# A change to a kernel

A Trainium2 kernel in Tile for eight cores. Each change is traced through the code before it is run; then its result is given, and at the end why.

## The inputs

From the reference program:

~~~python
D_MODEL = 1024
BATCH = 1
SEQ = 2048
DEPTH = 1
D_MIX = D_MODEL
D_LRU = D_MIX // 2
LRU_HEADS = 8
LRU_HEAD_DIM = D_LRU // LRU_HEADS
LRU_CONV = 4
LRU_C = 8.0
D_POOL = D_MIX - D_LRU
POOL_WINDOWS = (2, 4, 8, 16)
POOL_GROUPS = len(POOL_WINDOWS)
POOL_GROUP_DIM = D_POOL // POOL_GROUPS
D_IN = 2 * D_LRU + D_POOL
D_FF = 3 * D_MODEL
FFN_CONV = 3
D_PLE = 256
EPS = 1e-6
kernel_name = 'hybrid_rglru_pool_block'
_drawn_inputs = setup_float32
def setup_float32(seed: int = 0) -> dict:
    key = jax.random.key(0)
    ks = jax.random.split(key, 26)
    f32 = jnp.float32
    def nrm(k, shape, fan_in):
        return jax.random.normal(k, shape, f32) * (fan_in ** -0.5)
    def gain(k, shape):
        return 1.0 + 0.05 * jax.random.normal(k, shape, f32)
    def small(k, shape):
        return 0.02 * jax.random.normal(k, shape, f32)
    a_target = jax.random.uniform(ks[9], (DEPTH, D_LRU), f32, 0.9, 0.999)
    base = a_target ** (1.0 / LRU_C)
    lam = jnp.log(base) - jnp.log1p(-base)
    return {
        'x': jax.random.normal(ks[0], (BATCH, SEQ, D_MODEL), f32),
        'p': jax.random.normal(ks[1], (DEPTH, BATCH, SEQ, D_PLE), f32),
        'g_mix': gain(ks[2], (DEPTH, D_MODEL)),
        'w_in': nrm(ks[3], (DEPTH, D_MODEL, D_IN), D_MODEL),
        'w_conv_lru': nrm(ks[4], (DEPTH, LRU_CONV, D_LRU), LRU_CONV),
        'b_conv_lru': small(ks[5], (DEPTH, D_LRU)),
        'w_a': nrm(ks[6], (DEPTH, LRU_HEADS, LRU_HEAD_DIM, LRU_HEAD_DIM), LRU_HEAD_DIM),
        'b_a': small(ks[7], (DEPTH, D_LRU)),
        'w_x': nrm(ks[8], (DEPTH, LRU_HEADS, LRU_HEAD_DIM, LRU_HEAD_DIM), LRU_HEAD_DIM),
        'b_x': small(ks[10], (DEPTH, D_LRU)),
        'lam': lam,
        'w_pool': nrm(ks[11], (DEPTH, POOL_GROUPS, POOL_GROUP_DIM, POOL_GROUP_DIM), POOL_GROUP_DIM),
        'b_pool': small(ks[12], (DEPTH, D_POOL)),
        'pool_scale': gain(ks[13], (DEPTH, D_POOL)),
        'w_out': nrm(ks[14], (DEPTH, D_MIX, D_MODEL), D_MIX),
        'g_ffn': gain(ks[15], (DEPTH, D_MODEL)),
        'w_up': nrm(ks[16], (DEPTH, D_MODEL, 2 * D_FF), D_MODEL),
        'w_conv_ffn': nrm(ks[17], (DEPTH, FFN_CONV, 2 * D_FF), FFN_CONV),
        'b_conv_ffn': small(ks[18], (DEPTH, 2 * D_FF)),
        'w_down': nrm(ks[19], (DEPTH, D_FF, D_MODEL), D_FF),
        'g_ple': gain(ks[20], (DEPTH, D_MODEL)),
        'w_ple_gate': nrm(ks[21], (DEPTH, D_MODEL, D_MODEL), D_MODEL),
        'b_ple_gate': small(ks[22], (DEPTH, D_MODEL)),
        'w_ple_proj': nrm(ks[23], (DEPTH, D_PLE, D_MODEL), D_PLE),
        'g_final': gain(ks[24], (D_MODEL,)),
    }
def setup_float32(seed=0):
    import zlib
    import numpy as np
    out = dict(_drawn_inputs(seed))
    spreads = {}
    factors = {'b_a': 36.713,
     'b_x': 28.019,
     'b_pool': 4.837,
     'b_conv_ffn': 4.577,
     'g_ple': 8.0,
     'b_ple_gate': 47.963}
    for name, (base, spread) in spreads.items():
        noise = np.random.default_rng([zlib.crc32(name.encode()), seed]).standard_normal(out[name].shape)
        drawn = base * np.exp(spread * noise) if base else spread * noise
        out[name] = __import__('jax').numpy.asarray(drawn.astype(out[name].dtype))
    for name, factor in factors.items():
        out[name] = (out[name] * factor).astype(out[name].dtype)
    return out
def setup_inputs():
    return {k: jnp.asarray(v).astype(jnp.bfloat16) for k, v in setup_float32(0).items()}
~~~

## The kernel

This version passes the check below.

~~~python
from contextlib import ExitStack
import numpy as np
from concourse import bass, mybir
from concourse.libnrt import (PhysicalAddress, get_dma_mask_from_physical,
                              logical_to_physical_core_id)
from concourse.masks import make_identity
AF = mybir.ActivationFunctionType
ALU = mybir.AluOpType
F32 = mybir.dt.float32
BF16 = mybir.dt.bfloat16
ET = mybir.EngineType
ALL = ("core_a", "core_b", "hbm")
P = 128
D = 1024
T = 256
HF = 2
J = T + HF
HX = 18
NX = T + HX
W = 512
KD = D // P
FF = 3072
NP = FF // P
EPS = 1e-6
GROUPS = [list(range(8))]
WINDOWS = (2, 4, 8, 16)
def input_shard_spec():
    return {"p": (None, None, ALL, None)}
def _core_tables():
    t = np.zeros((8, 64 + 64 + 80), np.float32)
    for c in range(8):
        t[c, 0] = 1.0 if c > 0 else 0.0
        m = np.array([1.0 if r < c else 0.0 for r in range(8)], np.float32)
        t[c, 8:40] = np.tile(m, 4)
        t[c, 40:72] = np.tile(1.0 - m, 4)
        for g, w in enumerate(WINDOWS):
            for j in range(HX):
                tok = c * T - HF + j
                t[c, 80 + g * HX + j] = w / min(max(tok, 0) + 1, w)
    return t
def kernel(tc, ins, outs):
    nc = tc.nc
    out = outs[0]
    x = ins["x"]
    act = nc.scalar.activation
    dve = nc.vector
    pool = nc.gpsimd
    mm = nc.tensor.matmul
    pid = nc.sync.partition_id()
    tab_np = _core_tables()
    NT = tab_np.shape[1]
    tab_d = nc.inline_tensor(tab_np, name="core_tab")
    with ExitStack() as es:
        cst = es.enter_context(tc.sbuf_pool(name="cst", bufs=1))
        wp = es.enter_context(tc.sbuf_pool(name="wp", bufs=7))
        wd = es.enter_context(tc.sbuf_pool(name="wd", bufs=6))
        es.enter_context(tc.manual_schedule(engines={ET.PE, ET.SP}))
        ps = es.enter_context(tc.psum_pool(name="ps", bufs=8))
        front = ExitStack()
        front.enter_context(tc.manual_schedule(engines={ET.Activation, ET.DVE, ET.Pool}))
        def bank(name, dt=F32):
            return ps.tile([P, W if dt == F32 else 2 * W], dt, name=name, tag="bk")
        def wchunk(src2d, c, name, parts=1):
            t = wp.tile([P, KD, W], BF16, name=name, tag="w")
            n = W // parts
            for h in range(parts):
                nc.sync.dma_start(
                    out=t[:, :, h * n:(h + 1) * n],
                    in_=src2d[:, c * W + h * n:c * W + (h + 1) * n].rearrange("(k p) f -> p k f", p=P))
            return t
        xo = cst.tile([P, 2, D], BF16, name="xo")
        xh = cst.tile([P, D], BF16, name="xh")
        tab = cst.tile([P, NT], F32, name="tab")
        wab = cst.tile([P, 2, 4, P], BF16, name="wab")
        stA = cst.tile([P, P], BF16, name="stA")
        stB = cst.tile([P, P], BF16, name="stB")
        warm = cst.tile([P, W], BF16, name="warm")
        eps = cst.tile([P, 1], F32, name="eps")
        dve.memset(eps[:], EPS)
        dum = cst.tile([P, 1], F32, name="dum")
        act(dum[:], eps[:], AF.Exp)
        dve.memset(warm[:], 0.0)
        dve.memset(stA[:], 0.0)
        dve.memset(xh[:], 0.0)
        dve.memset(wab[:], 0.0)
        ident = cst.tile([P, P], BF16, name="ident")
        make_identity(nc, ident[:])
        every = cst.tile([P, 8, 8], F32, name="every")
        exch = ExitStack()
        xcc = exch.enter_context(tc.collective(replica_groups=GROUPS, shared_outs=[every[:]], sems=1))
        for a in range(2):
            nc.sync.dma_start(out=xo[:, a, :], in_=x[0, bass.ds(pid * T + a * P, P), :])
        hoff = (pid + 7) % 8 * T + (T - HX)
        nc.sync.dma_start(out=xh[:HX], in_=x[0, bass.ds(hoff, HX), :])
        w_in = ins["w_in"][0]
        nc.sync.dma_start(
            out=tab[:], in_=tab_d[bass.ds(pid, 1), :].partition_broadcast(P))
        w_lru = wchunk(w_in, 0, "w_lru", 2)
        def rows_of(names, t):
            r, at = 0, {}
            for k, eng in names:
                ap = ins[k][0]
                ap = ap.rearrange("k c -> (k c)") if len(ap.shape) == 2 else ap
                m = ap.shape[0] // P
                eng.dma_start(out=t[r:r + m, :], in_=ap.rearrange("(r c) -> r c", c=P))
                at[k] = r
                r += m
            return at, r
        stL = cst.tile([4, P], BF16, name="stL")
        nc.scalar.dma_start(out=stL[:], in_=ins["lam"][0].rearrange("(r c) -> r c", c=P))
        atA, nA = rows_of((("g_mix", nc.scalar), ("w_conv_lru", nc.scalar), ("b_conv_lru", pool),
                           ("b_a", pool), ("b_x", pool)), stA)
        for q, nm in enumerate(("w_a", "w_x")):
            wv = ins[nm][0].rearrange("(c two) i j -> two i c j", two=2)
            for h in range(2):
                pool.dma_start(out=wab[h * 64:(h + 1) * 64, q, :, h * 64:(h + 1) * 64], in_=wv[h])
        mhalf = cst.tile([P, 2], F32, name="mhalf")
        dve.memset(mhalf[:], -0.5)
        mean1 = cst.tile([P, P], BF16, name="mean1")
        dve.memset(mean1[:], 1.0 / D)
        wps = bank("wps")
        for i in range(8):
            mm(wps[:], warm[:, :P], warm[:], start=True, stop=True)
        w_pl = wchunk(w_in, 2, "w_pl")
        atB, nB = rows_of([(k, nc.sync) for k in ("b_pool", "pool_scale", "g_ffn", "g_ple")], stB)
        wpool = cst.tile([P, 4, P], BF16, name="wpool")
        nc.sync.dma_start(out=wpool[:], in_=ins["w_pool"][0].rearrange("g c d -> c g d"))
        w_gt = wchunk(w_in, 1, "w_gt")
        w_out = [wchunk(ins["w_out"][0], c, f"w_out{c}") for c in (0, 1)]
        stf = cst.tile([96, 2, P], BF16, name="stf")
        wcf = ins["w_conv_ffn"][0].rearrange("k (r c) -> (k r) c", c=P)
        nc.sync.dma_start(out=stf[0:96, 0, :], in_=wcf[0:96])
        nc.sync.dma_start(out=stf[0:48, 1, :], in_=wcf[96:144])
        nc.sync.dma_start(out=stf[48:96, 1, :], in_=ins["b_conv_ffn"][0].rearrange("(r c) -> r c", c=P))
        ptok = cst.tile([P, 2, 256], BF16, name="ptok")
        wproj = cst.tile([P, 2, D], BF16, name="wproj")
        def transpose_cols(src, n, name):
            pst = bank("pst", BF16)
            nc.tensor.transpose(pst[:, :n], src, ident[:n, :n])
            t = cst.tile([P, n], F32, name=name)
            dve.tensor_copy(t[:], pst[:, :n])
            return t
        mxs = ExitStack()
        mx = mxs.enter_context(tc.sbuf_pool(name="mx", bufs=1))
        stat = cst.tile([P, 8], F32, name="stat")
        lamT = transpose_cols(stL[:], 4, "lamT")
        for i in range(9):
            mm(wps[:], warm[:, :P], warm[:], start=True, stop=True)
        sm = cst.tile([P, 24, 4], F32, name="sm")
        lam = lamT[:]
        ab, e, d2, s, s2, q, sp, s4 = (sm[:, i, :] for i in range(8))
        dve.tensor_scalar(sp, lam, -1.0, 0.0, ALU.mult, ALU.max)
        act(ab, lam, AF.Abs)
        act(e, ab, AF.Exp, scale=-1.0)
        soft = [lambda: dve.tensor_scalar(d2, e, 2.0, None, ALU.add),
                lambda: dve.reciprocal(d2, d2),
                lambda: dve.tensor_tensor(s, e, d2, ALU.mult),
                lambda: dve.tensor_tensor(s2, s, s, ALU.mult),
                lambda: dve.tensor_scalar(q, s2, 1.0 / 13, None, ALU.mult)]
        for c_ in (11, 9, 7, 5, 3):
            soft.append(lambda c_=c_: dve.scalar_tensor_tensor(q, q, 1.0 / c_, s2, ALU.add, ALU.mult))
        soft += [lambda: dve.scalar_tensor_tensor(q, q, 1.0, s, ALU.add, ALU.mult),
                 lambda: dve.scalar_tensor_tensor(sp, q, 2.0, sp, ALU.mult, ALU.add),
                 lambda: dve.tensor_scalar(s4, sp, 4.0, None, ALU.mult)]
        junk = mx.tile([P, D], BF16, name="junk")
        junk2 = mx.tile([P, D], BF16, name="junk2", tag="j2")
        act(junk[:], xo[:, 0, :], AF.Square, scale=1.0 / 32, accum_out=stat[:, 0:1])
        dve.scalar_tensor_tensor(junk2[:], xo[:, 1, :], 1.0 / D, xo[:, 1, :], ALU.mult, ALU.mult,
                                 accum_out=stat[:, 1:2])
        act(junk[:, :W], xh[:, :W], AF.Square, scale=1.0 / 32, accum_out=stat[:, 2:3])
        dve.scalar_tensor_tensor(junk2[:, W:], xh[:, W:], 1.0 / D, xh[:, W:], ALU.mult, ALU.mult,
                                 accum_out=stat[:, 3:4])
        for f in soft[:5]:
            f()
        dgr = mx.tile([P, 3, P], BF16, name="dgr")
        pool.tensor_scalar(stat[:, 4:6], stat[:, 0:2], EPS, 1.0, ALU.add, ALU.mult)
        pool.tensor_tensor(stat[:, 4:6], stat[:, 4:6], mhalf[:], ALU.pow)
        pool.tensor_scalar(stat[:, 6:7], stat[:, 2:3], stat[:, 3:4], EPS, ALU.add, ALU.add)
        pool.tensor_tensor(stat[:, 6:7], stat[:, 6:7], mhalf[:, 0:1], ALU.pow)
        colA = transpose_cols(stA[:], P, "colA")
        def ca_(nm, i=0, n=1):
            return colA[:, atA[nm] + i:atA[nm] + i + n]
        for a in range(2):
            dve.tensor_scalar(dgr[:, a, :], ident[:], stat[:, 4 + a:5 + a], None, ALU.mult)
        dve.tensor_scalar(dgr[:, 2, :HX], ident[:, :HX], stat[:, 6:7], tab[:, 0:1], ALU.mult, ALU.mult)
        for f in soft[5:]:
            f()
        uT = mx.tile([P, KD, NX], BF16, name="uT", tag="uT")
        for k in range(KD):
            pt_ = bank("ptr")
            sl = slice(k * P, (k + 1) * P)
            mm(pt_[:, HX:HX + P], xo[:, 0, sl], dgr[:, 0, :], start=True, stop=True, skip_group_check=True)
            mm(pt_[:, HX + P:NX], xo[:, 1, sl], dgr[:, 1, :], start=False, stop=True, skip_group_check=True)
            mm(pt_[:, 0:HX], xh[:, sl], dgr[:, 2, :HX], start=False, stop=True, skip_group_check=True)
            if k % 2:
                dve.tensor_scalar(uT[:, k, :], pt_[:, :NX], ca_("g_mix", k), None, ALU.mult)
            else:
                act(uT[:, k, :], pt_[:, :NX], AF.Identity, scale=ca_("g_mix", k))
        half = cst.tile([P, 28], F32, name="half")
        pool.tensor_scalar(half[:], colA[:, atA["w_conv_lru"]:atA["w_conv_lru"] + 28], 0.5, 1.0, ALU.mult, ALU.mult)
        def hc(nm, i):
            o = atA[nm] - atA["w_conv_lru"] + i
            return half[:, o:o + 1]
        def inproj(w, c, lo, name):
            z = bank(name)
            for k in range(KD):
                mm(z[:, :NX - lo], w[:, k, c * P:(c + 1) * P], uT[:, k, lo:],
                   start=(k == 0), stop=(k == KD - 1))
            return z
        LZ = HX - HF - 3
        NL = NX - LZ
        NZ = NX - 1
        xc = mx.tile([P, 4, J], F32, name="xc")
        xcb = mx.tile([P, 4, J], BF16, name="xcb")
        tg = mx.tile([P, 4, 2, J], F32, name="tg")
        vv = mx.tile([P, 4, J], F32, name="vv")
        vs = mx.tile([P, 4], F32, name="vs")
        av = mx.tile([P, 4, J], F32, name="av")
        a2 = mx.tile([P, 4, J], F32, name="a2")
        tt = mx.tile([P, 4, J], F32, name="tt", tag="tt")
        hh = mx.tile([P, 4, J], F32, name="hh")
        pp = mx.tile([P, 4, J], F32, name="pp")
        zp = mx.tile([P, 4, NZ], BF16, name="zp")
        yT = mx.tile([P, KD, J], BF16, name="yT")
        mine = mx.tile([P, 4, 2], F32, name="mine")
        zero = mx.tile([P, J], F32, name="zero")
        wpa = cst.tile([P, 3, 4, P], BF16, name="wpa")
        pool.memset(zero[:], 0.0)
        def conv_act(c, z):
            act(xc[:, c, :], z[:, 3:3 + J], AF.Identity, scale=hc("w_conv_lru", 12 + c),
                bias=hc("b_conv_lru", c))
        def conv(*steps):
            for c, k in steps:
                dve.scalar_tensor_tensor(xcb[:, c, :] if k == 2 else xc[:, c, :], zs[c][:, k:k + J],
                                         hc("w_conv_lru", 4 * k + c), xc[:, c, :], ALU.mult, ALU.add)
        def mask_xc(pr):
            m = pr_(xcb, pr)[:, :, 0:HF]
            dve.tensor_scalar(m, m, tab[:, 0:1], None, ALU.mult)
        def gate(c):
            for q_, nm in enumerate(("b_a", "b_x")):
                g = bank("g")
                mm(g[:, :J], wab[:, q_, c, :], xcb[:, c, :], start=True, stop=True)
                act(tg[:, c, q_, :], g[:, :J], AF.Tanh, bias=hc(nm, c))
        def vcol(c):
            dve.scalar_tensor_tensor(vv[:, c, :], tg[:, c, 0, :], 1.0, s4[:, c:c + 1].to_broadcast([P, J]),
                                     ALU.add, ALU.mult, accum_out=vs[:, c:c + 1])
        def pr_(t, pr):
            return t[:, 2 * pr:2 * pr + 2, :]
        def gx(pr):
            return tg[:, 2 * pr:2 * pr + 2, 1, :]
        def pool_in(g):
            z = inproj(w_pl, g, 1, "zp")
            if g == 3:
                return z
            act(zp[:, g, :], z[:, :NZ], AF.Identity)
        l1 = mx.tile([P, 4, NZ], BF16, name="l1", tag="l1")
        l2 = mx.tile([P, 3, NZ], BF16, name="l2", tag="l2")
        def pool_sums(pr):
            sl = slice(2 * pr, 2 * pr + 2)
            pool.tensor_tensor(l1[:, sl, 1:], zp[:, sl, 1:], zp[:, sl, :NZ - 1], ALU.add)
            lo = max(2 * pr, 1)
            pool.tensor_tensor(l2[:, lo - 1:2 * pr + 1, 3:], l1[:, lo:2 * pr + 2, 3:],
                               l1[:, lo:2 * pr + 2, 1:NZ - 2], ALU.add)
        zs = [inproj(w_lru, c, LZ, "zl") for c in range(4)]
        for g, w in enumerate(WINDOWS):
            pool.tensor_scalar(wpa[:, 0, g, :], wpool[:, g, :], 1.0 / w, 1.0, ALU.mult, ALU.mult)
            pool.tensor_scalar(wpa[:, 1, g, :], wpool[:, g, :], -1.0, 1.0, ALU.mult, ALU.mult)
        for c in range(3):
            conv_act(c, zs[c])
        conv((0, 0), (0, 1), (1, 0), (0, 2), (1, 1))
        gate(0)
        conv((2, 0), (1, 2), (2, 1))
        conv_act(3, zs[3])
        pool_in(0)
        vcol(0)
        gate(1)
        conv((3, 0), (2, 2), (3, 1))
        vcol(1)
        conv((3, 2),)
        mask_xc(0)
        pool_in(1)
        pool_sums(0)
        gate(2)
        act(pr_(tt, 0), pr_(vv, 0), AF.Tanh)
        act(pr_(a2, 0), pr_(vv, 0), AF.Exp, scale=-2.0)
        dve.scalar_tensor_tensor(gx(0), gx(0), 1.0, pr_(xcb, 0), ALU.add, ALU.mult)
        gate(3)
        vcol(2)
        vcol(3)
        pool_in(2)
        zp3 = pool_in(3)
        act(pr_(tt, 1), pr_(vv, 1), AF.Tanh)
        act(pr_(a2, 1), pr_(vv, 1), AF.Exp, scale=-2.0)
        dve.scalar_tensor_tensor(pr_(tt, 0), pr_(a2, 0), 1.0, pr_(tt, 0), ALU.add, ALU.mult)
        mask_xc(1)
        dve.tensor_tensor(vs[:], vs[:], vv[:, :, T], ALU.subtract)
        dve.scalar_tensor_tensor(gx(1), gx(1), 1.0, pr_(xcb, 1), ALU.add, ALU.mult)
        dve.tensor_tensor(vs[:], vs[:], vv[:, :, T + 1], ALU.subtract)
        dve.scalar_tensor_tensor(pr_(tt, 1), pr_(a2, 1), 1.0, pr_(tt, 1), ALU.add, ALU.mult)
        dve.tensor_copy(zp[:, 3, :], zp3[:, :NZ])
        act(mine[:, :, 0], vs[:], AF.Exp, scale=-1.0)
        act(pr_(tt, 0), pr_(tt, 0), AF.Sqrt)
        act(pr_(av, 0), pr_(a2, 0), AF.Sqrt)
        act(pr_(tt, 1), pr_(tt, 1), AF.Sqrt)
        act(pr_(av, 1), pr_(a2, 1), AF.Sqrt)
        pool_sums(1)
        NS = NZ - J + HX
        o = NZ - J
        l3 = mx.tile([P, 2, NS], F32, name="l3")
        l4 = mx.tile([P, NS], F32, name="l4")
        sbc = mx.tile([P, 4, HX], BF16, name="sbc")
        pool.tensor_tensor(l3[:, :, 7:], l2[:, 1:3, 7:NS], l2[:, 1:3, 3:NS - 4], ALU.add)
        pool.tensor_tensor(l4[:, 15:], l3[:, 1, 15:], l3[:, 1, 7:NS - 8], ALU.add)
        for g, src in enumerate((l1[:, 0], l2[:, 0], l3[:, 0], l4)):
            pool.tensor_tensor(sbc[:, g, :], src[:, o:NS], tab[:, 80 + g * HX:80 + (g + 1) * HX], ALU.mult)
        def p_scan(c):
            dve.tensor_tensor_scan(pp[:, c, :], av[:, c, :], zero[:], 1.0, ALU.mult, ALU.add)
        for pr in range(2):
            dve.tensor_tensor(gx(pr), pr_(tt, pr), gx(pr), ALU.mult)
            for c in (2 * pr, 2 * pr + 1):
                dve.tensor_tensor_scan(hh[:, c, :], av[:, c, :], tg[:, c, 1, :], 0.0, ALU.mult, ALU.add)
        dve.tensor_copy(mine[:, :, 1], hh[:, :, T - 1])
        (recv,) = xcc.sems
        xcc.remote_dma_broadcast_einops(
            every[:], mine[:].rearrange("p a b -> p (a b)"), remote_sem=recv,
            repeat="R p f -> S p R f")
        xcc.wait_inc(recv, 16, acquire=[every[:]])
        exch.close()
        zg = [inproj(w_gt, c, HX - HF, "zg") for c in range(4)]
        colB = transpose_cols(stB[:nB], nB, "colB")
        cf0 = transpose_cols(stf[:, 0, :], 96, "cf0")
        cf1 = transpose_cols(stf[:, 1, :], 96, "cf1")
        def cb_(nm, i=0, n=1):
            return colB[:, atB[nm] + i:atB[nm] + i + n]
        bps = sm[:, 12, :]
        dve.tensor_tensor(bps, cb_("b_pool", 0, 4), cb_("pool_scale", 0, 4), ALU.mult)
        p_scan(0)
        p_scan(1)
        gg = mx.tile([P, 4, J], F32, name="gg", tag="tt")
        for c in range(4):
            act(gg[:, c, :], zg[c][:, :J], AF.Gelu_apprx_tanh)
        for g in range(4):
            yp = bank("yp")
            src = l1[:, 0] if g == 0 else l2[:, g - 1]
            mm(yp[:, :J], wpa[:, 1, g, :], zp[:, g, o:], start=True, stop=False, skip_group_check=True)
            for sft in range(0, WINDOWS[g], 4):
                mm(yp[:, HX:J], wpa[:, 0, g, :], src[:, o + HX - sft:NZ - sft], start=False,
                   stop=False, skip_group_check=True)
            mm(yp[:, 0:HX], wpa[:, 0, g, :], sbc[:, g, :], start=False, stop=True, skip_group_check=True)
            act(yT[:, 4 + g, :], yp[:, :J], AF.Identity, scale=cb_("pool_scale", g), bias=bps[:, g:g + 1])
        nc.scalar.preload_act_table_set("natural_log_exp_and_others")
        for c in range(4):
            if c > 1:
                p_scan(c)
            dve.tensor_tensor(pp[:, c, :], pp[:, c, :], gg[:, c, :], ALU.mult)
            pool.tensor_tensor(hh[:, c, :], hh[:, c, :], gg[:, c, :], ALU.mult)
        ca = mx.tile([P, 4, 8], F32, name="ca")
        ch = mx.tile([P, 4, 8], F32, name="ch")
        co = mx.tile([P, 4, 8], F32, name="co")
        ev = every[:].rearrange("p r (c t) -> p t c r", t=2)
        flat = lambda t: t.rearrange("p c r -> p (c r)")
        mk = tab[:, 8:40].rearrange("p (c r) -> p c r", r=8)
        dve.tensor_tensor(ca[:], ev[:, 0], mk, ALU.mult)
        dve.tensor_tensor(ch[:], ev[:, 1], mk, ALU.mult)
        dve.tensor_tensor(flat(ca[:]), flat(ca[:]), tab[:, 40:72], ALU.add)
        dve.memset(ca[:, :, 0:1], 0.0)
        dve.tensor_tensor_scan(flat(co[:]), flat(ca[:]), flat(ch[:]), 0.0, ALU.mult, ALU.add)
        for c in range(4):
            dve.scalar_tensor_tensor(yT[:, c, :], pp[:, c, :], co[:, c, 7:8], hh[:, c, :],
                                     ALU.mult, ALU.add)
        hT = cst.tile([P, KD, J], BF16, name="hT")
        vT = cst.tile([P, KD, J], BF16, name="vT")
        hg = mx.tile([P, KD, J], BF16, name="hg", tag="uT")
        sq = mx.tile([P, KD, J], BF16, name="sq", tag="dgc")
        hps = []
        def wo(d, k):
            return w_out[d // 4][:, k, (d % 4) * P:(d % 4 + 1) * P]
        for d in range(KD):
            hp = bank("hp")
            hps.append(hp)
            sl = slice(d * P, (d + 1) * P)
            for k in range(4):
                mm(hp[:, :J], wo(d, 4 + k), yT[:, 4 + k, :], start=(k == 0), stop=False,
                   skip_group_check=True)
            mm(hp[:, 0:HF], xh[:, sl], ident[:, HX - HF:HX], start=False, stop=False,
               skip_group_check=True)
            for a in range(2):
                mm(hp[:, HF + a * P:HF + (a + 1) * P], xo[:, a, sl], ident[:], start=False, stop=False,
                   skip_group_check=True)
        for d in range(KD):
            hp = hps[d]
            for k in range(4):
                mm(hp[:, :J], wo(d, k), yT[:, k, :], start=False, stop=(k == 3), skip_group_check=True)
            act(sq[:, d, :], hp[:, :J], AF.Square)
            if d % 2:
                act(hT[:, d, :], hp[:, :J], AF.Identity)
            else:
                dve.tensor_copy(hT[:, d, :], hp[:, :J])
            if d >= 1:
                e_ = pool if d - 1 in (0, 2, 4) else dve
                e_.tensor_scalar(hg[:, d - 1, :], hT[:, d - 1, :], cb_("g_ffn", d - 1), 1.0, ALU.mult, ALU.mult)
        dve.tensor_scalar(hg[:, 7, :], hT[:, 7, :], cb_("g_ffn", 7), 1.0, ALU.mult, ALU.mult)
        dve.tensor_scalar(hg[:, :, 0:HF], hg[:, :, 0:HF], tab[:, 0:1], None, ALU.mult)
        ss = bank("ss")
        for d in range(KD):
            mm(ss[:, :J], mean1[:], sq[:, d, :], start=(d == 0), stop=(d == KD - 1))
        rf = mx.tile([P, J], F32, name="rf")
        rs = mx.tile([P, J], BF16, name="rs")
        act(rf[:], ss[:, :J], AF.Ln, bias=eps[:])
        act(rs[:], rf[:], AF.Exp, scale=-0.5)
        nc.scalar.preload_act_table(AF.Gelu_apprx_tanh)
        for d in range(KD):
            dve.tensor_tensor(vT[:, d, :], hg[:, d, :], rs[:], ALU.mult)
        front.close()
        def tap(k, i):
            r = k * 48 + i
            return (cf0 if r < 96 else cf1)[:, r % 96:r % 96 + 1]
        def fbias(i):
            return cf1[:, 48 + i:49 + i]
        mxs.close()
        fp = es.enter_context(tc.sbuf_pool(name="fp", bufs=1, reuse_waits="tile"))
        hF = fp.tile([P, NP, T], BF16, name="hF")
        w_up, w_down = ins["w_up"][0], ins["w_down"][0]
        bg_bc = cst.tile([P, D], BF16, name="bg_bc")
        gf_bc = cst.tile([P, D], BF16, name="gf_bc")
        acc = {}
        for a in range(2):
            acc[a] = [bank("acc"), bank("acc")]
            for d in range(KD):
                mm(acc[a][d // 4][:, (d % 4) * P:(d % 4 + 1) * P],
                   hT[:, d, HF + a * P:HF + (a + 1) * P], ident[:],
                   start=(d % 4 == 0), stop=False, skip_group_check=True)
        def gate_loads(t):
            dve.tensor_copy(t[:, 0, 0:8], every[:, 0, :])
        def down(a, i, lo, n):
            mm(acc[a][lo // W][:, lo % W:lo % W + n], hF[:, i, a * P:(a + 1) * P],
               wdn[i // 4][:, i % 4, lo:lo + n], start=False, stop=(i == NP - 1), skip_group_check=True)
        wdn, wple, og = [], [], []
        pT = fp.tile([P, 2, T], BF16, name="pT")
        proj = cst.tile([P, 2, D], BF16, name="proj")
        def proj_part(j):
            if j == 0:
                ptb = bank("ptb", BF16)
                for k in range(2):
                    for a in range(2):
                        nc.tensor.transpose(ptb[:, k * T + a * P:k * T + (a + 1) * P],
                                            ptok[:, a, k * P:(k + 1) * P], ident[:])
                dve.tensor_copy(pT[:].rearrange("p k t -> p (k t)"), ptb[:, :2 * T])
                return
            a, n = (j - 1) // 2, (j - 1) % 2
            pj = bank("pj")
            for k in range(2):
                mm(pj[:], pT[:, k, a * P:(a + 1) * P], wproj[:, k, n * W:(n + 1) * W],
                   start=(k == 0), stop=(k == 1))
            act(proj[:, a, n * W:(n + 1) * W], pj[:], AF.Identity, scale=0.5)
        LAG = 2
        for i in range(NP):
            if i % 4 == 0:
                wg = wchunk(w_up, i // 4, "wg")
                wv_ = wchunk(w_up, 6 + i // 4, "wv")
                t = wd.tile([P, 4, D], BF16, name="wdn", tag="wdn")
                if i == 0:
                    gate_loads(t)
                nc.sync.dma_start(out=t[:], in_=w_down[i * P:(i + 4) * P, :].rearrange(
                    "(k p) f -> p k f", p=P))
                wdn.append(t)
                if i == 0:
                    nc.sync.dma_start(out=ptok[:], in_=ins["p"][0, 0].rearrange("(a q) c -> q a c", q=P))
                    nc.sync.dma_start(out=wproj[:], in_=ins["w_ple_proj"][0].rearrange("(k q) f -> q k f", q=P))
            cs = slice((i % 4) * P, (i % 4 + 1) * P)
            tl = []
            for half, w in enumerate((wg, wv_)):
                u = bank("u")
                for k in range(KD):
                    mm(u[:, :J], w[:, k, cs], vT[:, k, :], start=(k == 0), stop=(k == KD - 1))
                ti = half * NP + i
                t = fp.tile([P, T], F32, name="t", tag=f"t{half}", bufs=3)
                act(t[:], u[:, 2:2 + T], AF.Identity, scale=tap(2, ti), bias=fbias(ti))
                for k in (1, 0):
                    dve.scalar_tensor_tensor(t[:], u[:, k:k + T], tap(k, ti), t[:], ALU.mult, ALU.add)
                tl.append(t)
            act(tl[0][:], tl[0][:], AF.Gelu_apprx_tanh)
            dve.tensor_tensor(hF[:, i, :], tl[0][:], tl[1][:], ALU.mult)
            if i >= LAG:
                for n in range(2):
                    down(0, i - LAG, n * W, W)
            if i >= 8 and i % 3 == 2 and (i - 8) // 3 < 5:
                proj_part((i - 8) // 3)
        for c in range(2):
            wple.append(wchunk(ins["w_ple_gate"][0], c, f"wple{c}"))
        nc.sync.dma_start(out=bg_bc[:], in_=ins["b_ple_gate"][0:1, :].partition_broadcast(P))
        nc.sync.dma_start(out=gf_bc[:], in_=ins["g_final"][None, :].partition_broadcast(P))
        for k in range(KD):
            for c in range(2):
                pool.tensor_scalar(wple[c][:, k, :], wple[c][:, k, :], cb_("g_ple", k), 1.0, ALU.mult, ALU.mult)
        for s_ in range(4):
            og.append(wp.tile([P, KD, W], BF16, name=f"og{s_}", tag="w"))
        st2 = fp.tile([P, 2, 16], F32, name="st2")
        ple = {}
        def norm_col(a, src, dst):
            lo, n = src
            t = st2[:, a, 14:15]
            dve.tensor_scalar(t, st2[:, a, lo:lo + 1], st2[:, a, lo + 1:lo + 2], EPS, ALU.add, ALU.add)
            for j in range(2, n):
                dve.tensor_tensor(t, t, st2[:, a, lo + j:lo + j + 1], ALU.add)
            pool.tensor_tensor(st2[:, a, dst:dst + 1], t, mhalf[:, 0:1], ALU.pow)
        def ple_part(a, j, lo, n):
            if a not in ple:
                hb = fp.tile([P, D], BF16, name="hb", tag="hb", bufs=2)
                jk = fp.tile([P, W], BF16, name="jk", tag="jk", bufs=2)
                qT = fp.tile([P, D], BF16, name="qT", tag="qT", bufs=2)
                ple[a] = hb, jk, qT, bank("qps", BF16)
            hb, jk, qT, qps = ple[a]
            src = acc[a][lo // W][:, lo % W:lo % W + n]
            dve.tensor_copy(hb[:, lo:lo + n], src)
            act(jk[:, :n], src, AF.Square, scale=1.0 / 32, accum_out=st2[:, a, j:j + 1])
        def ple_tr(a, lo, n):
            hb, jk, qT, qps = ple[a]
            for k in range(lo // P, (lo + n) // P):
                nc.tensor.transpose(qps[:, k * P:(k + 1) * P], hb[:, k * P:(k + 1) * P], ident[:])
            dve.tensor_copy(qT[:, lo:lo + n], qps[:, lo:lo + n])
        def ple_mm(a, ks):
            hb, jk, qT, qps = ple[a]
            if 0 in ks:
                ple[a, "gp"] = [bank("gp"), bank("gp")]
            gp = ple[a, "gp"]
            for n in range(2):
                for k in ks:
                    mm(gp[n][:], qT[:, k * P:(k + 1) * P], wple[n][:, k, :],
                       start=(k == 0), stop=(k == KD - 1))
        def ple_out(a, width, cc):
            hb, jk, qT, qps = ple[a]
            gp = ple[a, "gp"]
            nsub = D // width
            for j in range(nsub):
                lo = j * width
                ns = slice(lo, lo + width)
                lg = fp.tile([P, W], F32, name="lg", tag="lg", bufs=2)
                lt = fp.tile([P, W], BF16, name="lt", tag="lt", bufs=2)
                h2 = acc[a][lo // W][:, lo % W:lo % W + width]
                dve.scalar_tensor_tensor(lg[:, :width], gp[lo // W][:, lo % W:lo % W + width],
                                         st2[:, a, 4:5], bg_bc[:, ns], ALU.mult, ALU.add)
                act(lt[:, :width], lg[:, :width], AF.Tanh, scale=0.5)
                dve.scalar_tensor_tensor(lt[:, :width], lt[:, :width], 1.0, proj[:, a, ns], ALU.add, ALU.mult)
                mm(h2, ident[:], lt[:, :width], start=False, stop=True, skip_group_check=True)
                act(jk[:, :width], h2, AF.Square, scale=1.0 / 32, accum_out=st2[:, a, 5 + j:6 + j])
            norm_col(a, (5, nsub), 10)
            r = st2[:, a, 10:11]
            fo = [fp.tile([P, W], BF16, name="fo", tag="fo", bufs=4) for _ in range(2)]
            dve.scalar_tensor_tensor(fo[0][:], acc[a][0][:], r, gf_bc[:, :W], ALU.mult, ALU.mult)
            gather(a, 0, fo[0], cc)
            fs = fp.tile([P, W], BF16, name="fs", tag="fs", bufs=1)
            act(fs[:], acc[a][1][:], AF.Identity, scale=r)
            dve.tensor_tensor(fo[1][:], fs[:], gf_bc[:, W:], ALU.mult)
            gather(a, 1, fo[1], cc)
        def gather(a, n, fo, cc):
            s_ = 2 * a + n
            dst = og[s_]
            for arm in tc.SwitchCoreId([ET.Pool], n=128):
                r = arm.logical % 8
                phys = [logical_to_physical_core_id(arm.logical - r + q_, arm.node_id_4, trn_type="TRN2")
                        for q_ in range(8)]
                pa = PhysicalAddress.from_phys(phys[0], node_id=arm.node_id_4)
                cc.remote_dma(dst[:, r, :], fo[:], remote_sem=cc.sems[s_],
                              dma_engine_mask=get_dma_mask_from_physical(phys[r], phys[0]),
                              pid=pa.pnc, routing_id=pa.rid)
                if r == 0:
                    total = sum(get_dma_mask_from_physical(f, phys[0]).bit_count() for f in phys)
                    cc.wait_inc(cc.sems[s_], total, acquire=[dst[:]])
            view = out[0].rearrange("(r a p) f -> a p r f", r=8, a=2)[a][:, :, n * W:(n + 1) * W]
            with tc.If(pid == 0):
                nc.sync.dma_start(out=view, in_=dst[:])
        with tc.collective(replica_groups=GROUPS, shared_outs=[t[:] for t in og], sems=4) as cc:
            for i in range(NP - LAG, NP):
                for n in range(2):
                    down(0, i, n * W, W)
            for n in range(2):
                ple_part(0, n, n * W, W)
            norm_col(0, (0, 2), 4)
            for i in range(8):
                down(1, i, 0, W)
            ple_tr(0, 0, D)
            for i in range(8, NP):
                down(1, i, 0, W)
            ple_part(1, 0, 0, W)
            ple_mm(0, range(KD))
            for i in range(8):
                down(1, i, W, 384)
            ple_tr(1, 0, W)
            for i in range(8, NP):
                down(1, i, W, 384)
            ple_part(1, 1, W, 384)
            ple_out(0, W, cc)
            ple_mm(1, range(4))
            ple_tr(1, W, 384)
            for i in range(NP):
                down(1, i, W + 384, P)
            ple_part(1, 2, W + 384, P)
            ple_mm(1, range(4, 7))
            ple_tr(1, W + 384, P)
            ple_mm(1, range(7, KD))
            norm_col(1, (0, 3), 4)
            ple_out(1, 256, cc)
~~~

## The check

Each version is built for the chip and then run in the instruction-level simulator with its race detector on. The run must end, and the outputs must be finite and agree with the reference within bounds. A version can fail by a data race, a semaphore race, a deadlock, NaN or inf, wrong values, a read of memory that it has not written, or a refusal by the build. The simulator fills memory that was never written with NaN and refuses most reads of bytes that still belong to an earlier tile. Tile gives a tile its slot at its first write; tiles of one tag take their slots in the order in which the code first writes them, while other ready work may be reordered; a deadlock over slots is found when the kernel is built.

## Change 1, to the kernel above

~~~diff
--- before.py
+++ after.py
@@ -32,7 +32,11 @@
         t[c, 0] = 1.0 if c > 0 else 0.0
         m = np.array([1.0 if r < c else 0.0 for r in range(8)], np.float32)
         t[c, 8:40] = np.tile(m, 4)
-        t[c, 40:72] = np.tile(1.0 - m, 4)
+        later = 1.0 - m
+        later[0] = 0.0
+        t[c, 40:72] = np.tile(later, 4)
+        m[0] = 0.0
+        t[c, 152:184] = np.tile(m, 4)
         for g, w in enumerate(WINDOWS):
             for j in range(HX):
                 tok = c * T - HF + j
@@ -125,13 +129,13 @@
         atB, nB = rows_of([(k, nc.sync) for k in ("b_pool", "pool_scale", "g_ffn", "g_ple")], stB)
         wpool = cst.tile([P, 4, P], BF16, name="wpool")
         nc.sync.dma_start(out=wpool[:], in_=ins["w_pool"][0].rearrange("g c d -> c g d"))
-        w_gt = wchunk(w_in, 1, "w_gt")
-        w_out = [wchunk(ins["w_out"][0], c, f"w_out{c}") for c in (0, 1)]
         stf = cst.tile([96, 2, P], BF16, name="stf")
         wcf = ins["w_conv_ffn"][0].rearrange("k (r c) -> (k r) c", c=P)
         nc.sync.dma_start(out=stf[0:96, 0, :], in_=wcf[0:96])
         nc.sync.dma_start(out=stf[0:48, 1, :], in_=wcf[96:144])
         nc.sync.dma_start(out=stf[48:96, 1, :], in_=ins["b_conv_ffn"][0].rearrange("(r c) -> r c", c=P))
+        w_gt = wchunk(w_in, 1, "w_gt")
+        w_out = [wchunk(ins["w_out"][0], c, f"w_out{c}") for c in (0, 1)]
         ptok = cst.tile([P, 2, 256], BF16, name="ptok")
         wproj = cst.tile([P, 2, D], BF16, name="wproj")
         def transpose_cols(src, n, name):
@@ -183,8 +187,7 @@
         for a in range(2):
             dve.tensor_scalar(dgr[:, a, :], ident[:], stat[:, 4 + a:5 + a], None, ALU.mult)
         dve.tensor_scalar(dgr[:, 2, :HX], ident[:, :HX], stat[:, 6:7], tab[:, 0:1], ALU.mult, ALU.mult)
-        for f in soft[5:]:
-            f()
+        soft = iter(soft[5:])
         uT = mx.tile([P, KD, NX], BF16, name="uT", tag="uT")
         for k in range(KD):
             pt_ = bank("ptr")
@@ -233,6 +236,9 @@
             for c, k in steps:
                 dve.scalar_tensor_tensor(xcb[:, c, :] if k == 2 else xc[:, c, :], zs[c][:, k:k + J],
                                          hc("w_conv_lru", 4 * k + c), xc[:, c, :], ALU.mult, ALU.add)
+                f = next(soft, None)
+                if f:
+                    f()
         def mask_xc(pr):
             m = pr_(xcb, pr)[:, :, 0:HF]
             dve.tensor_scalar(m, m, tab[:, 0:1], None, ALU.mult)
@@ -255,12 +261,12 @@
             act(zp[:, g, :], z[:, :NZ], AF.Identity)
         l1 = mx.tile([P, 4, NZ], BF16, name="l1", tag="l1")
         l2 = mx.tile([P, 3, NZ], BF16, name="l2", tag="l2")
-        def pool_sums(pr):
-            sl = slice(2 * pr, 2 * pr + 2)
-            pool.tensor_tensor(l1[:, sl, 1:], zp[:, sl, 1:], zp[:, sl, :NZ - 1], ALU.add)
-            lo = max(2 * pr, 1)
-            pool.tensor_tensor(l2[:, lo - 1:2 * pr + 1, 3:], l1[:, lo:2 * pr + 2, 3:],
-                               l1[:, lo:2 * pr + 2, 1:NZ - 2], ALU.add)
+        def pool_sums(g):
+            pool.tensor_tensor(l1[:, g, 1:], zp[:, g, 1:], zp[:, g, :NZ - 1], ALU.add)
+            if g:
+                pool.tensor_tensor(l2[:, g - 1, 3:], l1[:, g, 3:], l1[:, g, 1:NZ - 2], ALU.add)
+        def p_scan(c):
+            dve.tensor_tensor_scan(pp[:, c, :], av[:, c, :], zero[:], 1.0, ALU.mult, ALU.add)
         zs = [inproj(w_lru, c, LZ, "zl") for c in range(4)]
         for g, w in enumerate(WINDOWS):
             pool.tensor_scalar(wpa[:, 0, g, :], wpool[:, g, :], 1.0 / w, 1.0, ALU.mult, ALU.mult)
@@ -280,6 +286,7 @@
         mask_xc(0)
         pool_in(1)
         pool_sums(0)
+        pool_sums(1)
         gate(2)
         act(pr_(tt, 0), pr_(vv, 0), AF.Tanh)
         act(pr_(a2, 0), pr_(vv, 0), AF.Exp, scale=-2.0)
@@ -298,12 +305,18 @@
         dve.tensor_tensor(vs[:], vs[:], vv[:, :, T + 1], ALU.subtract)
         dve.scalar_tensor_tensor(pr_(tt, 1), pr_(a2, 1), 1.0, pr_(tt, 1), ALU.add, ALU.mult)
         dve.tensor_copy(zp[:, 3, :], zp3[:, :NZ])
+        colB = transpose_cols(stB[:nB], nB, "colB")
+        cf0 = transpose_cols(stf[:, 0, :], 96, "cf0")
+        cf1 = transpose_cols(stf[:, 1, :], 96, "cf1")
+        p_scan(0)
+        p_scan(1)
+        act(pr_(av, 0), pr_(vv, 0), AF.Exp, scale=-1.0)
         act(mine[:, :, 0], vs[:], AF.Exp, scale=-1.0)
         act(pr_(tt, 0), pr_(tt, 0), AF.Sqrt)
-        act(pr_(av, 0), pr_(a2, 0), AF.Sqrt)
         act(pr_(tt, 1), pr_(tt, 1), AF.Sqrt)
         act(pr_(av, 1), pr_(a2, 1), AF.Sqrt)
-        pool_sums(1)
+        pool_sums(2)
+        pool_sums(3)
         NS = NZ - J + HX
         o = NZ - J
         l3 = mx.tile([P, 2, NS], F32, name="l3")
@@ -313,8 +326,6 @@
         pool.tensor_tensor(l4[:, 15:], l3[:, 1, 15:], l3[:, 1, 7:NS - 8], ALU.add)
         for g, src in enumerate((l1[:, 0], l2[:, 0], l3[:, 0], l4)):
             pool.tensor_tensor(sbc[:, g, :], src[:, o:NS], tab[:, 80 + g * HX:80 + (g + 1) * HX], ALU.mult)
-        def p_scan(c):
-            dve.tensor_tensor_scan(pp[:, c, :], av[:, c, :], zero[:], 1.0, ALU.mult, ALU.add)
         for pr in range(2):
             dve.tensor_tensor(gx(pr), pr_(tt, pr), gx(pr), ALU.mult)
             for c in (2 * pr, 2 * pr + 1):
@@ -327,15 +338,10 @@
         xcc.wait_inc(recv, 16, acquire=[every[:]])
         exch.close()
         zg = [inproj(w_gt, c, HX - HF, "zg") for c in range(4)]
-        colB = transpose_cols(stB[:nB], nB, "colB")
-        cf0 = transpose_cols(stf[:, 0, :], 96, "cf0")
-        cf1 = transpose_cols(stf[:, 1, :], 96, "cf1")
         def cb_(nm, i=0, n=1):
             return colB[:, atB[nm] + i:atB[nm] + i + n]
         bps = sm[:, 12, :]
         dve.tensor_tensor(bps, cb_("b_pool", 0, 4), cb_("pool_scale", 0, 4), ALU.mult)
-        p_scan(0)
-        p_scan(1)
         gg = mx.tile([P, 4, J], F32, name="gg", tag="tt")
         for c in range(4):
             act(gg[:, c, :], zg[c][:, :J], AF.Gelu_apprx_tanh)
@@ -360,10 +366,10 @@
         ev = every[:].rearrange("p r (c t) -> p t c r", t=2)
         flat = lambda t: t.rearrange("p c r -> p (c r)")
         mk = tab[:, 8:40].rearrange("p (c r) -> p c r", r=8)
-        dve.tensor_tensor(ca[:], ev[:, 0], mk, ALU.mult)
+        mka = tab[:, 152:184].rearrange("p (c r) -> p c r", r=8)
+        dve.tensor_tensor(ca[:], ev[:, 0], mka, ALU.mult)
         dve.tensor_tensor(ch[:], ev[:, 1], mk, ALU.mult)
         dve.tensor_tensor(flat(ca[:]), flat(ca[:]), tab[:, 40:72], ALU.add)
-        dve.memset(ca[:, :, 0:1], 0.0)
         dve.tensor_tensor_scan(flat(co[:]), flat(ca[:]), flat(ch[:]), 0.0, ALU.mult, ALU.add)
         for c in range(4):
             dve.scalar_tensor_tensor(yT[:, c, :], pp[:, c, :], co[:, c, 7:8], hh[:, c, :],
@@ -387,10 +393,16 @@
             for a in range(2):
                 mm(hp[:, HF + a * P:HF + (a + 1) * P], xo[:, a, sl], ident[:], start=False, stop=False,
                    skip_group_check=True)
+        def sumsq(d):
+            mm(ss[:, :J], mean1[:], sq[:, d, :], start=(d == 0), stop=(d == KD - 1))
         for d in range(KD):
             hp = hps[d]
             for k in range(4):
                 mm(hp[:, :J], wo(d, k), yT[:, k, :], start=False, stop=(k == 3), skip_group_check=True)
+            if d == 2:
+                ss = bank("ss")
+            if d >= 2:
+                sumsq(d - 2)
             act(sq[:, d, :], hp[:, :J], AF.Square)
             if d % 2:
                 act(hT[:, d, :], hp[:, :J], AF.Identity)
@@ -401,9 +413,8 @@
                 e_.tensor_scalar(hg[:, d - 1, :], hT[:, d - 1, :], cb_("g_ffn", d - 1), 1.0, ALU.mult, ALU.mult)
         dve.tensor_scalar(hg[:, 7, :], hT[:, 7, :], cb_("g_ffn", 7), 1.0, ALU.mult, ALU.mult)
         dve.tensor_scalar(hg[:, :, 0:HF], hg[:, :, 0:HF], tab[:, 0:1], None, ALU.mult)
-        ss = bank("ss")
-        for d in range(KD):
-            mm(ss[:, :J], mean1[:], sq[:, d, :], start=(d == 0), stop=(d == KD - 1))
+        sumsq(KD - 2)
+        sumsq(KD - 1)
         rf = mx.tile([P, J], F32, name="rf")
         rs = mx.tile([P, J], BF16, name="rs")
         act(rf[:], ss[:, :J], AF.Ln, bias=eps[:])
~~~

### Trace

1. The hunks, in the diff's order.
 - `_core_tables`: columns 40:72 now hold `later` with entry 0 of each group zeroed. Columns 152:184 get a second mask whose entry 0 is zeroed.
 - The `stf` loads move ahead of the `w_gt` and `w_out` chunks on the SP queue (tag "w", bufs 7).
 - `soft[5:]` becomes an iterator, drained one item per `conv` step on DVE.
 - `pool_sums` takes one group instead of a pair. Its calls become 0, 1 early and 2, 3 late.
 - `p_scan` is defined earlier. `p_scan(0)` and `p_scan(1)` move up, next to the three `transpose_cols` calls for `colB`, `cf0`, `cf1`.
 - `av` pair 0 is now made by `act(pr_(av, 0), pr_(vv, 0), AF.Exp, scale=-1.0)` instead of by Sqrt of `a2`.
 - The combine uses `mka` for `ca`, and the memset of `ca[:, :, 0:1]` is gone.
 - The `ss` bank is taken at d == 2, and its matmuls are interleaved through `sumsq`.

2. Table columns. The width is 64 + 64 + 80 = 208. The pool factors occupy 80 to 80 + 4*18 = 152, so 152:184 is free and in bounds. `np.tile(m, 4)` copies, so `m[0] = 0.0` after columns 8:40 were written leaves `mk` unchanged. For r = 0, `ca` = ev*0 + 0 = 0, which is what the removed memset gave. For r >= 1 both tables hold the old values. The reset at the start of each group of 8 in the flat scan survives. This closes.

3. SP loads. The tag "w" tiles are still first written in the order w_lru, w_pl, w_gt, w_out0, w_out1: five tiles in seven slots. `stf[0:96, 0]`, `stf[0:48, 1]` and `stf[48:96, 1]` together fill 96 rows of both planes before `cf0` and `cf1` transpose them. `stB` is loaded by `rows_of` for its `nB` rows, and `stB[:nB]` reads only those. Nothing here fails.

4. The softplus chain. Question: does `s4` exist before `vcol(0)` reads it? `soft` has 5 + 5 + 3 = 13 items, so 8 remain after `soft[:5]`. The first `conv` call has five steps and drains five; the second, `conv((2, 0), (1, 2), (2, 1))`, has three and drains the last three, among them the write of `s4`. `vcol(0)` comes after that second call. The lambdas look up `q`, `s`, `s2`, `sp`, `e`, `d2` when called; between the definition and the last call none of these names is rebound in the kernel's scope, since `gate` uses `q_` and `conv` binds `f` locally. All of it stays on DVE in code order. This closes.

5. `pool_sums`. Group 0 writes `l1[:, 0, 1:]`. Group 1 writes `l1[:, 1, 1:]` and then `l2[:, 0, 3:]`, from columns 3 up and 1 to NZ-2, all written by the first instruction. Both come after `pool_in(1)`. Groups 2 and 3 follow `pool_in(2)` and the copy into `zp[:, 3, :]`, and they write `l2` planes 1 and 2. The index g-1 runs 0, 1, 2 within the three planes. The operands are SBUF only, as GpSimd requires. This closes.

6. The moved scans. The new sequence is:
 `dve.tensor_copy(zp[:, 3, :], zp3[:, :NZ])`, three `transpose_cols`, `p_scan(0)`, `p_scan(1)`, `act(pr_(av, 0), pr_(vv, 0), AF.Exp, scale=-1.0)`.
 `p_scan(c)` is `dve.tensor_tensor_scan(pp[:, c, :], av[:, c, :], zero[:], 1.0, ALU.mult, ALU.add)`, so it reads `av[:, 0, :]` and `av[:, 1, :]`.
 Question: who has written those bytes by then? `av = mx.tile([P, 4, J], F32, name="av")` is only the declaration. Searching the code before the scans: `conv_act` writes `xc`, `gate` writes `tg`, `vcol` writes `vv` and `vs`, and the activations write `tt` and `a2`. None of them names `av`, and there is no memset of it.
 The first write of planes 0 and 1 is the Exp line, which comes after both scans in program order. The writes of planes 2 and 3 (`act(pr_(av, 1), ...)`) come later still.

7. Could dependency tracking turn this the right way round? Dependencies are taken from the access history in the order in which the code is traced. When `p_scan(0)` is traced, `av` has no earlier writer, so there is no read-after-write edge to record. The Exp traced afterwards can only be ordered behind the scan as a write after a read. `front` also puts Activation, DVE and Pool under `manual_schedule`, so DVE keeps the scans in their written place. A favourable schedule in which Exp runs first is therefore not available; the wrong order is the one the program states.
 Moreover, `av` gets its slot at its first write, so at the scans the tile has no slot with contents of its own. Either the read is refused for that reason, or it meets memory that was never written.

8. Is the result replaced later? The later loop says `if c > 1: p_scan(c)`, so planes 0 and 1 of `pp` are scanned only here. Their values go on into `pp * gg` and into `yT[:, c, :]`. The read is live.

9. The Exp itself. vv = s4*(tanh + 1), a2 = exp(-2*vv), so sqrt(a2) = exp(-vv): the algebra agrees with the old `av`. `mine` and `hh` read `av` after it is written. Only the placement against `p_scan` is at fault.

10. PSUM around the transposes. Each `pst` is one bank of tag "bk", written by TensorE and read by one DVE copy. On PE they follow `zp3`'s matmuls and precede `zg`. `zp3`'s reader, the `zp[:, 3, :]` copy, comes before the `pst` copies on DVE, so no slot waits on a later instruction. This closes.

11. `ss` at d == 2. The eight `hp` banks fill all eight slots, so `ss` needs one freed. `hps[0]` is last read by the Square and by the hT copy at d = 0, both issued before `sumsq(0)`, which follows `hps[2]`'s matmuls. Those readers need only work written earlier, so no cycle forms. The trips are `sumsq(0)` at d = 2, `sumsq(5)` at d = 7, then 6 and 7 after the loop; start is at 0 and stop at 7. `sq[:, d-2]` was written two trips earlier. `ss` has its own bank, so its start clears no `hp` group: the Trainium skill's PSUM page limits that clearing to the output's own 2 KiB bank and quadrants.

12. Weighing. The tables, softplus, pool sums, transposes and `ss` all hold. The scans of `av` planes 0 and 1 ahead of the tile's first write are certain on every schedule, because code order itself puts the read first. NaN in `pp` would be only the consequence; the first fault met is the read of an unwritten tile. The forecast is a failure by a read of memory that was never written.

Verdict before the run: it reads memory that it has not written, or goes out of bounds (chance of passing: 2 in 100).

### Result

The version read memory that it had not written, or went out of bounds.

~~~text
concourse.bass_interp.WorkerFailure: Worker process crashed during simulation: 1 (exit code 1), 2 (exit code 1), 3 (exit code 1), 4 (exit code 1), 5 (exit code 1), 6 (exit code 1), 7 (exit code 1), 8 (exit code 1)
Worker 1 raised RuntimeError: Attempt to read data for sbuf tensor av_279 (id: 43) accessed memory that's uninitialized
(The other workers' errors are in this exception's `raised`, and on stderr.)
~~~

## Trying a fix

Step 6 found it: the message's sbuf tensor `av_279` is the tile `av`, which `p_scan(0)` and `p_scan(1)` read before the Exp. The repair must put that write first; moving only this line keeps the scans early and the Exp in place of Sqrt.

~~~diff
--- before.py
+++ after.py
@@ -309,7 +309,7 @@
         cf0 = transpose_cols(stf[:, 0, :], 96, "cf0")
         cf1 = transpose_cols(stf[:, 1, :], 96, "cf1")
+        act(pr_(av, 0), pr_(vv, 0), AF.Exp, scale=-1.0)
         p_scan(0)
         p_scan(1)
-        act(pr_(av, 0), pr_(vv, 0), AF.Exp, scale=-1.0)
         act(mine[:, :, 0], vs[:], AF.Exp, scale=-1.0)
         act(pr_(tt, 0), pr_(tt, 0), AF.Sqrt)
~~~

The Exp writes planes 0 and 1 of `av` from `vv`, complete since `vcol(1)`, so both scans now have a recorded writer. The new wait of DVE on Activation closes no cycle: the Exp and everything ahead of it need only DVE work written earlier. No tile or bank is added. The remaining risk is a fault that the crash hid, in the early `ss` bank or the mask columns; both count out sound, so a pass is likely. Chance of passing: 93 in 100.

The patched version passed the check.

The pass confirms that the scans' read was the fault; the patched version was not run on a chip. The patch cures it: both scans now wait for the Exp, and no part of the change is given up. Moving only the scans below the Exp would mend it equally. The forecast's "need only DVE work written earlier" is false: Activation's earlier lines also read TensorE results, such as `g[:, :J]`. The mask and `ss` hunks were not tested alone.

## Why change 1 failed

Tile records dependencies in traced order, so in straight code it does not by itself hold a reader for a write traced after it; the rule comes from the dependency tracking that step 7 uses, and the code. In the kernel before change 1 the scans stood after `act(pr_(av, 0), pr_(a2, 0), AF.Sqrt)`, which protected them.

A chip would be harmed too: with nothing making the scan wait for the Exp, `pp` planes 0 and 1 would be computed from whatever bytes lay there, and they feed `yT` with no second scan, since the later loop scans only for `c > 1`.

The trace in hindsight. The forecast before the first run was right, and step 6 decided it by searching for any writer of `av` before the scans.

Step 7 left open a refusal because "the tile has no slot with contents of its own"; the message instead calls the memory uninitialized, which is step 7's alternative, memory that was never written. Step 9 is false where it says that `mine` reads `av`: `mine` is filled from `vs` and from `hh`, and only `hh` is scanned from `av`; its conclusion about placement stands.

The remaining counts hold: 13 softplus items, 8 left and drained by five and three conv steps; columns 80 to 152; eight `hp` banks.

The patched version leaves the table, softplus, pool-sum, transpose and `ss` edits as they were, so its pass supports steps 2 to 5, 10 and 11 in the simulator, though no run tested any of these edits alone.

To carry over. When a scan or other reader is moved earlier in a Tile kernel, find each line that writes the values it needs and check that every one of them is traced before it; a write traced afterwards is ordered behind the read.
